# A change to a kernel

A Trainium2 kernel in raw Bass. Each change is traced through the code before it is run; then its result is given, and at the end why.

## The inputs

From the reference program:

~~~python
D_MODEL = 1024
BATCH = 1
SEQ = 512
DEPTH = 1
DEC_BATCH = 8
DEC_SEQ = 8
PAST_LEN = 2048
PAGE_SIZE = 128
HEAD_DIM = 64
A_WINDOWS = (128, 512, 2048)
A_DILATIONS = (1, 4, 16)
A_GROUPS = 3
A_HEADS_PER_GROUP = 4
A_HEADS = A_GROUPS * A_HEADS_PER_GROUP
A_OUT = A_HEADS_PER_GROUP * HEAD_DIM
B_HEADS = 8
B_OUT = B_HEADS * HEAD_DIM
Q_BLOCK = 128
ROPE_THETA = 10000.0
RMS_EPS = 1e-6
FORGET_BIAS = 2.0
N_EXPERT_GROUPS = 4
EXPERTS_PER_GROUP = 8
INNER_TOP_K = 2
EXPERT_HIDDEN = 256
IN_SPLITS = (A_HEADS * HEAD_DIM, A_HEADS * HEAD_DIM, A_HEADS * HEAD_DIM, B_OUT, B_OUT, B_OUT, B_HEADS, D_MODEL, D_MODEL)
IN_WIDTH = sum(IN_SPLITS)
kernel_name = 'hybrid_dilated_fox_hmoe_step'
~~~

The reference program's inputs, by name, type and shape:

~~~text
x_prompt: float32 [1, 512, 1024]
x_sample: float32 [8, 8, 1024]
cache_a1_kv: float32 [1, 8, 128, 2, 4, 64]
cache_a2_kv: float32 [1, 8, 512, 2, 4, 64]
cache_a3_kv: float32 [1, 8, 2048, 2, 4, 64]
cache_b_k: float32 [1, 160, 128, 8, 64]
cache_b_v: float32 [1, 160, 128, 8, 64]
cache_b_logf: float32 [1, 160, 128, 8]
page_table: int32 [8, 16]
c_prompt: float32 [1, 1024]
c_sample: float32 [8, 1024]
w_ada: float32 [1, 1024, 6144]
b_ada: float32 [1, 6144]
g_pre_mix: float32 [1, 1024]
g_post_mix: float32 [1, 1024]
g_pre_ffn: float32 [1, 1024]
g_post_ffn: float32 [1, 1024]
w_in: float32 [1, 1024, 5896]
b_f: float32 [1, 8]
w_pa: float32 [1, 256, 1024]
w_pb: float32 [1, 512, 1024]
w_o: float32 [1, 1024, 1024]
w_router_group: float32 [1, 1024, 4]
b_router_group: float32 [1, 4]
w_router_expert: float32 [1, 4, 1024, 8]
b_router_expert: float32 [1, 4, 8]
w_exp_gate: float32 [1, 4, 8, 1024, 256]
w_exp_up: float32 [1, 4, 8, 1024, 256]
w_exp_down: float32 [1, 4, 8, 256, 1024]
~~~

## The kernel

This version passes the check below. Parts that the changes do not touch are left out, as marked.

~~~python
import numpy as np
import concourse.bass as bass
from concourse import mybir
from concourse.alu_op_type import AluOpType as ALU
from contextlib import ExitStack
F32 = mybir.dt.float32
I32 = mybir.dt.int32
U32 = mybir.dt.uint32
ACT = mybir.ActivationFunctionType
AX = mybir.AxisListType.X
ds = bass.ds
P = 128
D = 1024
KD = D // P
SEQ, NSEQ, DEC = 512, 8, 8
NS = NSEQ * DEC
NT = SEQ + NS
HALF_D = D // 2
TILES = SEQ // P + 1
ROWS = [P] * (TILES - 1) + [NS]
PAST, PAGE = 2048, 128
PAGES = PAST // PAGE
POOL = 5 * NSEQ * PAGES // 4
HD = 64
GROUPS, AH, BH = 3, 4, 8
AW, BW = GROUPS * AH * HD, BH * HD
QA, KA, VA = 0, AW, 2 * AW
QB, KB, VB = 3 * AW, 3 * AW + BW, 3 * AW + 2 * BW
FL = 3 * AW + 3 * BW
QKV = FL + BH
CH = 8
CW = QKV // CH
ADA = 6 * D // 512
ADA_A = 4
# ... lines 35 to 43 left out
OVER = NT * TOPK // SLOTS
BLOCKS = EXPERTS + OVER
EXPERT_W = (2 * HID * D + HID * D) // P
GATE_UP, DOWN = slice(0, 2 * HID * D // P), slice(2 * HID * D // P, EXPERT_W)
W_SLOTS = 4
RING = 6
KV_RING = 6
RING_AT = VA + AH * HD
# ... lines 52 to 58 stand in the diff
    def __call__(self, ins):
        self.n += 1
        ins.then_inc(self.sem, 1)
        self.eng.wait_ge(self.sem, self.loop + self.n)
class Memory:
    def slot(self, u):
        return self.w[:, u * EXPERT_W:(u + 1) * EXPERT_W]
    def weights(self, b):
        return (self.slot(0), self.slot(2), self.slot(3), self.slot(1), self.turned[:, 0:EXPERT_W],
                self.mods[:, :, :].rearrange("p a n -> p (a n)"))[b % RING]
def build(nc, I, O):
    with ExitStack() as ctx:
        m = Memory()
        m.sb = lambda name, shape, dt=F32: ctx.enter_context(nc.sbuf_tensor(name, shape, dt))
# ... lines 73 to 80 left out
        m.hT = m.turned[:, 0:KD * NT].rearrange("p (k n) -> p k n", n=NT)
        prompt_o = m.turned[:, KD * NT:KD * NT + 6 * SEQ].rearrange("p (k n) -> p k n", n=SEQ)
        sample_o = m.turned[:, KD * NT + 6 * SEQ:].rearrange("p (k n) -> p k n", n=NS)
        m.oaT, m.obT, m.oaS, m.obS = prompt_o[:, 0:2, :], prompt_o[:, 2:6, :], sample_o[:, 0:2, :], sample_o[:, 2:6, :]
        m.in_mods = m.mods[:, :, :].rearrange("p a n -> p (a n)")
        m.ring = [m.qkv[:, i, RING_AT:RING_AT + GRANULE] for i in RING_TILES] + [m.in_mods[:, 2 * GRANULE:3 * GRANULE]]
        m.low = [m.qkv[:, i, 0:RING_AT] for i in range(TILES)]
        m.sc = m.spare[:, 0:2 * (PAST + NS)]
        m.sg = m.spare[:, 2 * (PAST + NS):2 * (PAST + NS) + 2 * KD * NS].rearrange("p (c b n) -> p c b n", b=2, n=NS)
        m.banks = [ctx.enter_context(nc.psum_tensor(f"bank{b}", [P, 512], F32)) for b in range(8)]
        m.h2 = nc.dram_tensor("h2", (NT, D), F32, kind="Internal").ap()
        m.y = nc.dram_tensor("y", (2 * TOPK * NT, D // 2), F32, kind="Internal").ap()
        m.terms = nc.dram_tensor("terms", (1 + NSEQ, 4 * D), F32, kind="Internal").ap()
# ... lines 94 to 100 left out
        m.wp_in, m.wo_in = [ctx.enter_context(nc.semaphore(n)) for n in ("w_p", "w_o")]
# ... lines 102 to 118 left out
        m.w_in = [ctx.enter_context(nc.semaphore(f"w_expert_in{u}")) for u in range(RING)]
# ... lines 120 to 131 left out
def constants():
# ... lines 133 to 136 left out
    pos[SEQ:NT] = PAST + np.tile(np.arange(DEC), NSEQ)
# ... lines 138 to 167 left out
    before = ((pg // PAGES == col // PAGES) & (pg < col)).astype(np.float32)
# ... lines 169 to 191 left out
def parts(i, width):
# ... lines 193 to 195 left out
def window_keys_in(eng, I, slot, arrived, u, g):
    name, t, t0 = window_of(g)
    n = min(t, 2)
    src = I[name][4 * u:4 * u + 4].rearrange("s (i c t) n -> (s i) t c n", c=4, t=t)[:, t0:t0 + n, :, 0:AH * HD]
    for x in range(n):
        dst = slot[:, x * 4 * AH * HD:(x + 1) * 4 * AH * HD].rearrange("p (c n) -> p c n", c=4)
        eng.dma_start(dst, src[:, x]).then_inc(arrived, 16)
def window_values_in(eng, I, slot, arrived, u, g):
    name, t, t0 = window_of(g)
    n = min(t, 2)
    for j in range(4):
        src = I[name][4 * u + j].rearrange("(p t) n -> p t n", t=t)[:, t0:t0 + n, AH * HD:2 * AH * HD]
        dst = slot[:, j * n * AH * HD:(j + 1) * n * AH * HD].rearrange("p (t n) -> p t n", t=n)
        eng.dma_start(dst, src).then_inc(arrived, 16)
def prompt_rows(O, m, g, part):
    keep, col = min(WIN[g], SEQ) // P, (KA, VA)[part]
    src = m.qkv[:, 4 - keep:4, col + g * AH * HD:col + (g + 1) * AH * HD]
# ... lines 213 to 217 left out
def ada_in(sp, I, m, x):
    g, k = x // KD, x % KD
    src = I["w_ada"][ADA_A + 4 * g:ADA_A + 4 * g + 4].rearrange("c p (k n) -> p c k n", k=KD)[:, :, k, :]
    sp.dma_start(m.ada_w[:, x % 2], src).then_inc(m.ada_in[x % 2], 16)
def phase_a(nc, I, O, m):
    with ExitStack() as ctx:
        sb = lambda name, shape, dt=F32: ctx.enter_context(nc.sbuf_tensor(name, shape, dt))
        used = []
        def sem(name):
            used.append(ctx.enter_context(nc.semaphore("a_" + name)))
            return used[-1]
        RING = 2
# ... lines 230 to 273 left out
        HALF = KD // 2
# ... lines 275 to 277 left out
        T, MODT = lambda i, b: m.banks[2 * (i % 2) + b], m.banks[6]
        @block.sync
        def _(sp):
            sp.dma_start(ct[:], I["cond"]).then_inc(cond, 16)
            for i in range(TILES):
                src = I["x_prompt"][i * P:(i + 1) * P, :] if i < last else I["x_sample"]
# ... lines 284 to 287 left out
            def piece(n):
                f, j = n // 4, n % 4
                src = I["w_ada"][0:ADA_A].rearrange("(t f) p (k n) -> p f t k n", f=2, k=KD)[:, f, :, 2 * j:2 * j + 2, :]
                sp.dma_start(piece_buf[n], src).then_inc(piece_in[SPOT[n]], 16)
            def half_chunk(f):
                cols = slice(HALF * CW * f, HALF * CW * (f + 1))
# ... lines 294 to 340 left out
        def _(pe):
# ... lines 342 to 350 left out
            def turn_mod(f):
# ... lines 352 to 354 left out
                for q in range(2):
                    at = slice(256 * f + q * P, 256 * f + (q + 1) * P)
# ... lines 357 to 526 left out
        def _(dve):
# ... lines 528 to 555 left out
            for f in range(2):
# ... lines 557 to 559 left out
                cols = MODT[:, 256 * f:256 * f + 256].rearrange("p (q s r) -> p q s r", q=2, s=4)
                nc.vector.tensor_copy(shT[:, HALF * f:HALF * f + HALF, :].rearrange("p (s q) r -> p q s r", q=2), cols[:, :, 0:2, 0:1 + NSEQ]).then_inc(cols_ok, 1)
                for s in range(2):
                    at = slice(HALF * f + 2 * s, HALF * f + 2 * s + 2)
# ... lines 564 to 638 left out
def phase_b(nc, I, O, m):
    with ExitStack() as ctx:
        sb = lambda name, shape, dt=F32: ctx.enter_context(nc.sbuf_tensor(name, shape, dt))
        def sem(name):
            m.finished.append(ctx.enter_context(nc.semaphore("b_" + name)))
            return m.finished[-1]
# ... lines 645 to 672 left out
        both = sb("bias_or_qk", [P, BH * SEQ + 4 * SEQ])
# ... lines 674 to 686 left out
        S = lambda e, b: m.banks[2 * (e % 2) + b]
# ... lines 688 to 713 left out
        def turned_to(kind, p, g, a):
            if kind == "b":
                return qk_b[:, p % 2, a, :], lambda bank: bank[:, :]
            dst = qk_a[:, p, 2 * g + a, :]
# ... lines 718 to 777 left out
        def _(pe):
# ... lines 779 to 785 left out
            def scores(e, n):
# ... lines 787 to 790 left out
                rows = lambda b: slice(64 * b, 64 * b + 64)
# ... lines 792 to 889 left out
        def _(act):
            def turn(kind, p, g):
# ... lines 892 to 894 left out
                dst, src = turned_to(kind, p, g, 0)
# ... lines 896 to 915 left out
            def outputs(n):
# ... lines 917 to 920 left out
                elif kind == "a":
# ... lines 922 to 925 left out
                    for b in range(2):
                        nc.scalar.activation(nat[n % 2][:, HD * b:HD * (b + 1)], OUT[:, HD * b:HD * (b + 1)], ACT.Copy,
                                             scale=den[:, 1, n, b:b + 1]).then_inc(nat_out, 1)
# ... lines 929 to 941 left out
        def _(dve):
            V = nc.vector
            def turn(kind, p, g):
# ... lines 945 to 947 left out
                dst, src = turned_to(kind, p, g, 1)
                V.tensor_copy(dst, src(S(at_front[turns[x]], 1))).then_inc(turn_d, 1)
# ... lines 950 to 1011 left out
            V.transpose(m.own_b[0:NS, 1], m.qkv[0:NS, 4, KB:KB + BW].rearrange("p (f j) -> p f j", j=32)).then_inc(own_t, 1)
            V.tensor_copy(m.vn[:, AW:AW + BW], m.qkv[0:NS, 4, VB:VB + BW]).then_inc(own_d, 1)
# ... lines 1014 to 1032 left out
def phase_c(nc, I, O, m):
    UNITS = [("a", 0), ("a", 1), ("b", 0), ("b", 1)]
    COUNT = [7, 7, PAGES, PAGES]
    STEPS = [(u, part, g) for u in range(len(UNITS)) for part in "kv" for g in range(COUNT[u])]
    N = len(STEPS)
    at = {x: n for n, x in enumerate(STEPS)}
# ... lines 1039 to 1041 left out
    AT = 13
    kind = lambda u: UNITS[u][0]
    own = lambda u: UNITS[u][1]
    TAIL, TAIL_SLOTS = 12, (4, 5, 0)
    slot_of = [n % KV_RING if n < N - TAIL else TAIL_SLOTS[(n - N + TAIL) % 3] for n in range(N)]
    before = [max((x for x in range(n) if slot_of[x] == slot_of[n]), default=None) for n in range(N)]
# ... lines 1048 to 1087 left out
    by_act = lambda x: uses[x][0] == "probs"
    act_num, dve_num = {}, {}
# ... lines 1090 to 1108 stand in the diff
        kt = m.in_mods[:, 0:2 * GRANULE].rearrange("p (u n) -> p u n", u=2)
        pt = sb("prob_t", [P, 2, 2, 4, 16, DEC])
# ... lines 1111 to 1113 left out
        mask_b, mask_a, own_head, fold_b, fold_a, to_b, to_a, one_seq = (consts[:, lo:hi] for lo, hi in zip(cuts[:-1], cuts[1:]))
        mask_b = mask_b.rearrange("p (u r) -> p u r", u=2)
        mask_a = mask_a.rearrange("p (u r) -> p u r", u=2)
        to_b = to_b.rearrange("p (h r) -> p h r", h=2)
# ... lines 1118 to 1124 stand in the diff
        dn = sb("denom", [P, 2, 2])
        one = sb("shares_of", [P, 2, 4])
# ... lines 1127 to 1139 stand in the diff
        cum = m.sc[:, 2048 + PAGE * BH:2048 + 2 * PAGE * BH].rearrange("p (h k) -> p h k", k=PAGE)
        early = bias[:].rearrange("p a n -> p (a n)")
        page_c = early[:, 0:PAGE + 2 * NS]
        pgt, seqof, tri8 = page_c[:, 0:PAGE], page_c[:, PAGE:PAGE + NS], page_c[0:NS, PAGE + NS:PAGE + 2 * NS]
# ... lines 1144 to 1148 left out
        ccum = nc.dram_tensor("c_past", (2, BH, 4, PAST), F32, kind="Internal").ap()
        page_in = [sem(f"page_in{x}") for x in range(KV_RING)]
# ... lines 1151 to 1162 stand in the diff
        S = lambda x: m.banks[x % 2]
        PB = lambda x: m.banks[2 + x % 2]
        GATE, BOTH = m.banks[4], m.banks[5]
# ... lines 1166 to 1181 left out
        def _(sp):
            ids = sorted(x.num for x in m.finished)
            assert ids == list(range(ids[0], ids[-1] + 1))
            sp.sem_clear(range(ids[0], ids[-1] + 1))
            def window(n):
# ... lines 1187 to 1198 stand in the diff
                if x >= 2:
                    sp.wait_ge(s_out, chunk_at[(u, 2 * (x - 2) + 1)] + 1)
                elif own(u):
                    sp.wait_ge(s_out, chunk_at[(u - 1, 2 * (x + 2) + 1)] + 1)
                for h in range(2):
# ... lines 1204 to 1225 stand in the diff
                        if t == (first + 4 * (x - 1) + 1 if x >= 2 else first - 4):
                            past_bias(u, x)
                if t == 13:
                    sp.wait_ge(terms, 3)
                    for j in range(4):
# ... lines 1231 to 1237 stand in the diff
            slots = EXPERT_W // D
            by_slot = m.slot(1).rearrange("p (k n) -> p k n", n=D)
            sp.wait_ge(v_used, v_num[N - 7] + 1)
            sp.dma_start(by_slot[:, 0:3, :], w_o[:, 0:3, :]).then_inc(m.wo_in, 16)
# ... lines 1242 to 1249 stand in the diff
            nc.gpsimd.memset(ones, 1.0).then_inc(ones_ok, 1)
            pool.wait_ge(pcol_in, 16)
            pool.indirect_dma_start(out=lf, out_offset=None, in_=I["cache_b_logf"],
                                    in_offset=bass.IndirectOffsetOnAxis(ap=pt_col[:, 0:1], axis=0)).then_inc(lf_in, 16)
            pool.dma_start(page_c, I["page_consts"]).then_inc(page_c_in, 16)
# ... lines 1255 to 1270 stand in the diff
            pool.wait_ge(v_used, len(v_num))
        @block.tensor
        def _(pe):
            def score(n):
# ... lines 1275 to 1277 left out
                bank, cols = S(x), kt[:, k_num[n] % 2, :]
# ... lines 1279 to 1313 left out
            def probs(x):
# ... lines 1315 to 1325 left out
                elif y < 8:
                    pe.wait_ge(ex, 2 + 2 * own(u) + y % 2 + 1)
                    for z in range(4):
                        lo = 512 * (y // 2)
                        rows = sc_b[:, y % 2, lo:lo + 512].rearrange("p (k c) -> p c k", c=4)[:, z]
# ... lines 1331 to 1335 left out
            def weigh(n):
# ... lines 1337 to 1341 left out
                if kind(u) == "a":
                    pe.wait_ge(p_act, act_num[use_of[("probs", u, g // 2)]] + 1)
                    cols = pt[:, g // 2 % 2, 0]
# ... lines 1345 to 1382 left out
            def fold(x):
# ... lines 1384 to 1389 left out
                else:
                    for z in range(4):
                        for s in range(4):
                            lo = 32 * z + DEC * s
                            mm = nc.tensor.matmul(PB(x)[:, lo:lo + DEC], osb[:, s, (z % 2) * P:(z % 2 + 1) * P],
# ... lines 1395 to 1403 left out
                    mm = nc.tensor.matmul(PB(x)[:, P + h * NS:P + (h + 1) * NS], totx[:, h, :], seqof, start=False, stop=True)
                mm.then_inc(p_done, 1)
# ... lines 1406 to 1431 stand in the diff
                for x in piece_at.get(t, []):
                    piece(*x)
# ... lines 1434 to 1440 left out
        def _(act):
            copy = lambda o, i: nc.scalar.activation(o, i, ACT.Copy)
            def copy_probs(x):
# ... lines 1444 to 1446 left out
                if kind(u) == "a" and y < 3:
                    if y >= 2 or u:
                        done = at[(u, "v", 2 * (y - 2) + 1)] if y >= 2 else at[(u - 1, "v", 6)]
                        act.wait_ge(v_used, v_num[done] + 1)
                    ins = copy(pt[:, y % 2, 0], by_seq(slice(0, P), 4))
                elif kind(u) == "a":
                    act.wait_ge(v_used, v_num[at[(u, "v", 3)]] + 1)
                    copy(pt[:, 1, 0, :, 0:4, :], by_seq(slice(0, P), 1))
                    ins = copy(pt_new[:], PB(x)[0:NS, P:4 * P].rearrange("p (c s q) -> p s c q", s=4, q=DEC))
                elif y < 8:
                    done = at[(u, "v", 4 * (y // 2 - 2) + 3)] if y >= 4 else at[(u - 1, "v", COUNT[u - 1] - 1)]
                    act.wait_ge(v_used, v_num[done] + 1)
                    ins = copy(pt[:, y // 2 % 2, y % 2], by_seq(slice(0, P), 4))
                else:
# ... lines 1461 to 1473 stand in the diff
                    act.wait_ge(mx, e + 1)
                    rows = sc_a[:, 0:AT * P + GROUPS * NS] if kind(u) == "a" else sc_b[:, h, :]
                    nc.scalar.activation(rows, rows, ACT.Exp, bias=nm[:, h:h + 1], accum_out=dn[:, h, 0:1]).then_inc(ex, 1)
            nc.scalar.preload_act_table_set("exp_and_others")
            for t in range(N + 1):
                for x in piece_at.get(t, []):
                    if x in sums:
                        gates(*x)
# ... lines 1482 to 1484 left out
                if t == 11:
                    act.wait_ge(pre, BH + 4)
                    for s in range(NSEQ):
                        act.dma_start(ccum[s // 4, :, s % 4, :].rearrange("h (g k) -> g h k", k=PAGE),
                                      lf[s * PAGES:(s + 1) * PAGES, :].rearrange("p (h k) -> p h k", k=PAGE)).then_inc(ccum_out, 16)
                for x in use_at.get((t, "after"), []):
                    if by_act(x):
                        copy_probs(x)
                if t + 1 < N and STEPS[t][1] == "k" and STEPS[t + 1][1] == "v":
# ... lines 1494 to 1500 stand in the diff
            act.wait_ge(ccum_out, 16 * NSEQ)
        @block.vector
        def _(dve):
            V = nc.vector
            def turn(n):
# ... lines 1506 to 1511 left out
                cols = kt[:, k_num[n] % 2, 0:f * ts * P].rearrange("p (f t i c) -> p t c f i", f=f, t=ts, c=4)
                rows = m.ring[slot_of[n]][:, 0:f * ts * P].rearrange("p (t c f j) -> p t c f j", t=ts, c=4, f=f)
# ... lines 1514 to 1518 left out
            def add_bias(u, c):
# ... lines 1520 to 1522 left out
                else:
                    dve.wait_ge(scored, k_num[at[(u, "k", min(2 * c + 1, COUNT[u] - 1))]] + 1)
                if c == 0 and u:
                    dve.wait_ge(p_done, max(n for n, y in enumerate(uses) if y[:2] == ("probs", u - 1)) + 1)
                if kind(u) == "a":
                    cols = slice(512 * c, 512 * c + (512 if c < 3 else P))
# ... lines 1529 to 1563 left out
            def out_rows(u):
                dve.wait_ge(p_dve, dve_num[use_of[("shares", u, 0)]] + 1)
                dve.wait_ge(v_used, v_num[at[(u, "v", COUNT[u] - 1)]] + 1)
# ... lines 1567 to 1602 left out
            def scaled_terms():
                dve.wait_ge(gain_in, 16 * 6)
                for lo, hi, a, plus in ((0, 64, 1, 0.0), (0, 64, 2, 1.0), (64, 128, 2, 0.0)):
                    rows = m.mod[lo:hi, a, :]
                    V.scalar_tensor_tensor(rows, rows, plus, gains[lo:hi, a - 1, :], ALU.add, ALU.mult).then_inc(terms, 1)
# ... lines 1608 to 1627 stand in the diff
                    if x[0] == "out":
# ... lines 1629 to 1652 left out
def phase_d(nc, I, O, m):
    with ExitStack() as ctx:
        sb = lambda name, shape, dt=F32: ctx.enter_context(nc.sbuf_tensor(name, shape, dt))
        sem = lambda name: ctx.enter_context(nc.semaphore("d_" + name))
        LW = NG + EXPERTS
        KEEP = EXPERT_W // D
        MORE = -(-NT // SLOTS) - 1
        LAST = TILES - 1
# ... lines 1661 to 1667 stand in the diff
        mixT = m.hT
        row = sb("mix_row", [P, D])
# ... lines 1670 to 1674 left out
        ss = sb("sums", [P, TILES, 8])
# ... lines 1676 to 1722 left out
        wp_in, wo_in = m.wp_in, m.wo_in
        x_in, con_in, term_in, rank_in = [sem(n) for n in ("rows", "const", "terms", "rank_consts")]
        h2_out = [sem(f"h2_out{b}") for b in range(2)]
        y_pe, y_out, mixed = [sem(n) for n in ("merge", "merge_read", "mixed")]
# ... lines 1727 to 1741 left out
        S, X = sems("main_", BUF), sems("more_", 1)
# ... lines 1743 to 1763 left out
        def gather(pool, s, p, at):
            pool.indirect_dma_start(out=m.hrow[part(p), p % 2, :], out_offset=None, in_=m.h2, in_offset=bass.IndirectOffsetOnAxis(ap=at, axis=0),
                                    bounds_check=NT - 1, oob_is_err=False).then_inc(s[f"gathered{p}"], 16)
        def scatter(pool, s, p, at):
            pool.indirect_dma_start(out=m.y, out_offset=bass.IndirectOffsetOnAxis(ap=at, axis=0), in_=y[:, p, :], in_offset=None,
                                    bounds_check=2 * TOPK * NT - 1, oob_is_err=False).then_inc(s[f"stored{p}"], 16)
# ... lines 1770 to 1848 left out
        def _(sp):
            def weights_in(e, b, half, arrived):
                sp.dma_start(m.weights(b)[:, half], e[:, half]).then_inc(arrived, 16)
            def expert_in(b):
                sp.dma_start(m.weights(b)[:, GATE_UP], I["w_exp"][b][:, GATE_UP]).then_inc(m.w_in[b], 16)
                sp.dma_start(m.weights(b)[:, DOWN], I["w_exp"][b][:, DOWN]).then_inc(m.down_in[b], 16)
            ids = sorted(x.num for x in m.sums_done)
            assert ids == list(range(ids[0], ids[-1] + 1))
            sp.sem_clear(range(ids[0], ids[-1] + 1))
# ... lines 1858 to 1861 left out
            sp.dma_start(m.mp[:].rearrange("p a n -> p (a n)"), m.terms[0, 0:3 * D].partition_broadcast(P)).then_inc(term_in, 16)
            for s in range(NSEQ):
                for h in range(2):
                    own = slice(h * NS + s * DEC, h * NS + (s + 1) * DEC)
                    src = m.terms[1 + s, 0:3 * D].rearrange("(a h n) -> h a n", a=3, h=2)[h]
                    sp.dma_start(m.ms[own], src.partition_broadcast(DEC)).then_inc(term_in, 16)
            sp.dma_start(wr[:].rearrange("p a n -> p (a n)"), I["w_r"]).then_inc(con_in, 16)
            sp.dma_start(br[:], I["b_r"].partition_broadcast(P)).then_inc(con_in, 16)
            for dst, name in ((iota, "iota"), (tok, "row_numbers"), (none, "no_row"), (later, "over_ids")):
                sp.dma_start(dst[:], I[name]).then_inc(con_in, 16)
# ... lines 1872 to 1875 left out
            sp.wait_ge(mixed, 2)
# ... lines 1877 to 1901 left out
            first = owner(slice(0, 1))
# ... lines 1903 to 1909 left out
            sp.dma_start(m.mp[:, 0, :], m.terms[0, 3 * D:4 * D].partition_broadcast(P)).then_inc(gate2_in, 16)
            for s in range(NSEQ):
                for h in range(2):
                    own = slice(h * NS + s * DEC, h * NS + (s + 1) * DEC)
                    src = m.terms[1 + s, 3 * D + h * HALF_D:3 * D + (h + 1) * HALF_D]
                    sp.dma_start(m.ms[own, 0, :], src.partition_broadcast(DEC)).then_inc(gate2_in, 16)
# ... lines 1916 to 1924 left out
            for h, (r, _) in enumerate(row_halves()):
                sp.dma_start(got[r, :, LAST, 0:HALF_D], by_half[h, SEQ:NT]).then_inc(picked_in[LAST], 16)
# ... lines 1927 to 1937 left out
            sp.wait_ge(m.s_keep, 16 * GROUPS * NSEQ)
        @block.tensor
        def _(pe):
            def mix(i, h, lo=0, hi=KD):
# ... lines 1942 to 1949 left out
            def mix_last():
                pe.wait_ge(mixed, 2)
# ... lines 1952 to 1987 left out
                    mm = nc.tensor.matmul(m.banks[2][0:ROWS[i], 0:LW], h2T[:, i % 2, k, 0:ROWS[i]], wr[:, k, :], start=k == 0, stop=k == KD - 1)
                mm.then_inc(lg_pe, 1)
# ... lines 1990 to 2002 stand in the diff
                mix(1, h)
            pe.wait_ge(con_in, 16 * CONST)
            strict, ones = rankc[:, 0:P], rankc[:, P:2 * P]
            def ranks(i, *pairs):
                for j, (consts, rows) in enumerate(pairs):
                    mm = nc.tensor.matmul(ranked(i), consts, rows, start=j == 0, stop=j == len(pairs) - 1)
                return mm
            def table(lo, hi, at, width, start=True, stop=True):
                for i in range(lo, hi):
# ... lines 2012 to 2071 left out
        def _(act):
            own = Link(act, act_own)
            def squares_of(i):
                if i == LAST:
                    act.wait_ge(wo_pe, 2 * LAST + len(LEFT))
                    act.wait_ge(filled, 3)
                    nc.scalar.activation(junk[:, 0:512], m.banks[4][:, :], ACT.Square, scale=1.0 / 32, accum_out=m.halves[:, 0, 0:1]).then_inc(pair_in, 1)
                    act.wait_ge(pair_out, 1)
                    own(nc.scalar.activation(ss[:, i, 3:4], m.banks[5][:, 0:1], ACT.Ln, bias=eps2[:, :]))
                    nc.scalar.activation(ss[:, i, 4:5], ss[:, i, 3:4], ACT.Exp, scale=-0.5).then_inc(rs, 1)
                    return
                rows = slice(0, ROWS[i])
# ... lines 2084 to 2089 left out
                nc.scalar.activation(ss[rows, i, 4:5], ss[rows, i, 3:4], ACT.Exp, scale=-0.5).then_inc(rs, 1)
            def squares_of_sum(i):
# ... lines 2092 to 2101 left out
                nc.scalar.activation(ss[:, i, 7:8], ss[:, i, 6:7], ACT.Exp, scale=-0.5).then_inc(rs, 1)
# ... lines 2103 to 2111 left out
            def softmaxes(batch, tiles):
                act.wait_ge(ex_in, 2 * batch + 1)
                nc.scalar.activation(z[:, tiles, :], z[:, tiles, :], ACT.Exp).then_inc(ex_out, 1)
                act.wait_ge(ex_in, 2 * batch + 2)
                nc.scalar.activation(f[:, 1, tiles], f[:, 0, tiles], ACT.Exp).then_inc(ex_out, 1)
# ... lines 2117 to 2157 left out
            def weighted(n):
# ... lines 2159 to 2161 left out
                nc.scalar.activation(got[:, 0, i, c], got[:, 0, i, c], ACT.Copy, scale=m.wt[:, i, 0:1]).then_inc(weighed, 1)
# ... lines 2163 to 2229 left out
        def _(dve):
# ... lines 2231 to 2249 left out
            def residual(i):
                rows = slice(0, ROWS[i])
# ... lines 2252 to 2280 left out
            def logits(i):
                rows = slice(0, ROWS[i])
# ... lines 2283 to 2338 left out
            def slots(lo, hi, n):
                T, wide = slice(lo, hi), hi - lo
                dve.wait_ge(rank_pe, n)
                dve.wait_ge(x_ok, LAST if hi < TILES else TILES)
# ... lines 2343 to 2354 left out
            rank, e, at0, q, blk, slot = (g[:, k, :, :] for k in range(6))
            flat = lambda x: x.rearrange("p c i -> p (c i)")
            def table_out(rows, places, at, width, n):
                dve.wait_ge(tab_pe, n)
                V.tensor_scalar(rows, m.banks[7][0:SLOTS, at:at + width], NO_ROW, None, ALU.add)
                V.tensor_scalar(places, m.banks[7][:, at + width:at + 2 * width], no_place[:], None, ALU.add).then_inc(tab_ok, 1)
# ... lines 2361 to 2446 left out
            dve.wait_ge(gate2_in, 16 * (1 + 2 * NSEQ))
# ... lines 2448 to 2469 left out
def kernel(**inputs):
    import concourse.bacc as bacc
    from concourse.bass_utils import run_bass_kernel_spmd as run
    a = {k: np.asarray(v) for k, v in inputs.items()}
    c = np.ascontiguousarray
    def tiles(w, parts):
# ... lines 2476 to 2487 stand in the diff
    down = wed.reshape(EXPERTS, HID // P, P, D).transpose(0, 2, 1, 3).reshape(EXPERTS, P, -1)
    ins = {
        "x_prompt": a["x_prompt"][0], "x_sample": a["x_sample"].reshape(NS, D),
# ... lines 2491 to 2508 stand in the diff
    }
    KVW = 2 * AH * HD
    outs = {
        "y_prompt": (SEQ, D), "y_sample": (NS, D),
        **{f"a{g + 1}_prompt": (min(WIN[g], SEQ), KVW) for g in range(GROUPS)},
        **{f"a{g + 1}_sample": (NSEQ, BUFROWS[g], KVW) for g in range(GROUPS)},
        "bk_prompt": (SEQ, BW), "bk_sample": (NS, BW), "bv_prompt": (SEQ, BW), "bv_sample": (NS, BW),
        "blogf_prompt": (SEQ, BH), "blogf_sample": (NS, BH),
    }
    nc = bacc.Bacc("TRN2", target_bir_lowering=False, num_devices=1)
    arrays, I, O = {}, {}, {}
    for name, arr in ins.items():
        arrays["in_" + name] = arr = c(arr)
        I[name] = nc.dram_tensor("in_" + name, arr.shape, mybir.dt.from_np(arr.dtype), kind="ExternalInput").ap()
    for name, shape in outs.items():
# ... lines 2524 to 2537 left out
~~~

## The check

Each version is built for the chip and then run in the instruction-level simulator with its race detector on. The run must end, and the outputs must be finite and agree with the reference within bounds. A version can fail by a data race, a semaphore race, a deadlock, NaN or inf, wrong values, a read of memory that it has not written, or a refusal by the build. The simulator fills memory that was never written with NaN and refuses most reads of bytes that still belong to an earlier tile. The race detector takes semaphore waits and drains, with what follows from them, as order. Queue order serves between TensorE's matmuls and transposes, except in the row-tile case below; on another engine it does not order a compute instruction's write after an earlier compute instruction's read, whatever the distance. It also counts as data races, when nothing orders them, two engines on one PSUM bank and 32-partition quadrant, reads included; two matmuls from different row tiles of one tiling mode into one bank and quadrant; and two Pool instructions in which different Q7 cores both read or both write the same 16 partitions, the cores being counted from each operand's start partition. A wait on an engine's compute instruction covers its earlier compute instructions. Most reads of SBUF or PSUM bytes last written under another tensor's name are refused, padding included.

## Change 1, to the kernel above

~~~diff
--- before.py
+++ after.py
@@ -52,7 +52,6 @@
 RING_TILES = (4, 0, 1, 2, 3)
 GRANULE = 2048
 QF, BF = AW // 32, BW // 32
-MIX_W = 2 * KD * P + 6 * P
 class Link:
     def __init__(self, eng, sem):
         self.eng, self.sem, self.n, self.loop = eng, sem, 0, 0
@@ -1090,19 +1089,25 @@
     for x in range(len(uses)):
         (act_num if by_act(x) else dve_num)[x] = len(act_num) if by_act(x) else len(dve_num)
     use_of = {x: n for n, x in enumerate(uses)}
+    PAIRS = KD // 2
     pieces = []
-    for c in range(KD):
-        for h in range(2):
-            pieces += [("gate", c, h, b, k0) for b in range(2) for k0 in (0, 4)] + [("out", c, h, 0, 0)]
-        pieces.append(("sample", c, 0, 0, 0))
+    for p in range(PAIRS):
+        parts = [(c, h) for c in (2 * p, 2 * p + 1) for h in range(2)]
+        for c, h in parts:
+            pieces += [("gate", c, h, 0, 0), ("gate", c, h, 0, 4)]
+        pieces.append(("sample", 2 * p, 0, 0, 0))
+        for c, h in parts:
+            pieces += [("gate", c, h, 1, 0), ("gate", c, h, 1, 4), ("out", c, h, 0, 0)]
+        pieces.append(("sample", 2 * p, 0, 1, 0))
     FIRST, END = 3, 80
     piece_at = {}
     for n, x in enumerate(pieces):
         piece_at.setdefault(FIRST + n * (END - FIRST) // len(pieces), []).append(x)
+    step_of = {x: t for t, xs in piece_at.items() for x in xs}
     items = [x[1:3] for x in pieces if x[0] == "out"]
-    sums = [x for x in pieces if x[0] == "sample" or (x[0] == "gate" and x[3:] == (1, 4))]
-    sum_of = {(x[0], *x[1:3]): n for n, x in enumerate(sums)}
-    chunk_end = {c: max(t for t, xs in piece_at.items() if any(x[1] == c for x in xs)) for c in range(KD)}
+    sums = [x for x in pieces if x[0] == "sample" or (x[0] == "gate" and x[4] == 4)]
+    sum_of = {x[0:4]: n for n, x in enumerate(sums)}
+    sums_by = lambda p, b: sum_of[("sample", 2 * p, 0, b)] + 1
     with ExitStack() as ctx:
         sb = lambda name, shape, dt=F32: ctx.enter_context(nc.sbuf_tensor(name, shape, dt))
         sem = lambda name: ctx.enter_context(nc.semaphore("c_" + name))
@@ -1118,7 +1123,7 @@
         new_bias = sb("new_bias", [P, 2, 2, NS])
         bias = sb("bias", [P, 4, 512])
         kept = sb("mixed", [P, 2, 512])
-        pg_k, pg_v = sb("key_pages", [P, 2 * PAGES], I32), sb("value_pages", [P, 4 * NSEQ], I32)
+        key_rows, value_rows = sb("key_rows", [P, 2 * PAGES], I32), sb("value_rows", [P, 4 * NSEQ], I32)
         run_id, pt_col = sb("run_ids", [P, 1], I32), sb("pages_col", [P, 1], I32)
         mx9 = sb("chunk_max", [P, 2, 9])
         nm = sb("neg_max", [P, 2])
@@ -1127,13 +1132,14 @@
         share = sb("shares", [P, 4])
         wmask = m.low[4][:, 0:AT * P]
         osb = m.own_b[:, :, :, :].rearrange("p a f q -> p (a f q)").rearrange("p (s n) -> p s n", s=4)
+        page_ids = osb[:, 0, 0:NSEQ * PAGES].bitcast(I32)
         sc_a = m.sc
         sc_b = m.sc.rearrange("p (h n) -> p h n", h=2)
-        buf = [m.low[2 * b] for b in range(2)], [m.low[2 * b + 1] for b in range(2)]
-        gate_w = [[even[:, 0:KD * P].rearrange("p (k n) -> p k n", n=P), odd[:, 0:KD * P].rearrange("p (k n) -> p k n", n=P)]
-                  for even, odd in zip(*buf)]
-        wp = [even[:, KD * P:].rearrange("p (k n) -> p k n", n=P) for even in buf[0]]
-        th, tm = m.low[1][:, KD * P:KD * P + 512], m.low[3][:, KD * P:KD * P + 512]
+        slices = [m.low[i][:, 256 * x:256 * (x + 1)] for i in range(4) for x in range(7)]
+        gate_w = [slices[0:8], slices[8:16]]
+        wp_a, wp_b = slices[16:18], slices[18:22]
+        th_a = {x: slices[22 + x] for x in range(4)}
+        th_b = slices[26:28]
         flat_wa = m.wa[:].rearrange("p u f q -> p (u f q)")
         mix = [kept[:, 0], kept[:, 1], *(flat_wa[:, 512 * x:512 * (x + 1)] for x in range(3)), *(m.low[4][:, 512 * x:512 * (x + 1)] for x in range(3))]
         lf = m.sc[:, 2048:2048 + PAGE * BH]
@@ -1151,12 +1157,12 @@
         arrived = lambda n: (page_in if kind(STEPS[n][0]) == "b" else m.kv_in)[slot_of[n]]
         pages_in, pcol_in, con_in, page_c_in, lf_in, ccum_out = [sem(n) for n in ("pages", "pages_col", "const", "page_const", "logf", "ccum")]
         bias_in = [sem(f"bias{x}") for x in range(4)]
-        gate_in = [sem(f"gate_w{x}") for x in range(2)]
+        gate_in, wp_in = [sem(f"gate_w{b}") for b in range(2)], sem("merge_w")
         gain_in, terms, terms_out = sem("gains"), sem("terms"), sem("terms_out")
         turned, scored, new_scored, s_out = [sem(n) for n in ("keys_turned", "scored", "new_scored", "score_out")]
         mx, ex, rd, shares_of, share_ok, v_used, o_out = [sem(n) for n in ("max", "exp", "recip", "shares_of", "share_ok", "v_used", "o_out")]
         p_done, p_act, p_dve = sem("pair_bank_filled"), sem("pair_bank_act"), sem("pair_bank_dve")
-        gate_pe, out_pe, th_ok, tm_ok, mixed, moved = [sem(n) for n in ("gate_sums", "out_sums", "tanh", "gated", "mixed", "mix_moved")]
+        gate_pe, out_pe, th_ok, gated, mixed, moved = [sem(n) for n in ("gate_sums", "out_sums", "tanh", "gated", "mixed", "mix_moved")]
         ones_ok, scan, lasts, off_ok, pre, idx_ok = [sem(n) for n in ("ones", "scan", "last_keys", "offsets", "prefix", "indices")]
         m.sums_done = [ones_ok, scan, lasts, off_ok, pre, idx_ok]
         block = ctx.enter_context(nc.Block(no_gpsimd_drain=True))
@@ -1187,12 +1193,22 @@
                 u, part, g = STEPS[n]
                 slot_free(sp, n)
                 (window_keys_in if part == "k" else window_values_in)(sp, I, m.ring[slot_of[n]], arrived(n), own(u), g)
-            def gate_weights(c):
-                if c >= 2:
-                    sp.wait_ge(out_pe, 2 * (c - 2) + 2)
-                    sp.wait_ge(gate_pe, 3 * (c - 2) + 3)
-                sp.dma_start(buf[0][c % 2], I["w_gate_mix"][c][:, 0:RING_AT]).then_inc(gate_in[c % 2], 16)
-                sp.dma_start(buf[1][c % 2][:, 0:KD * P], I["w_gate_mix"][c][:, RING_AT:MIX_W]).then_inc(gate_in[c % 2], 16)
+            def gate_weights(p, b):
+                if p:
+                    sp.wait_ge(gate_pe, sums_by(p - 1, b))
+                src = I["w_gates"][2 * b + p // 2].rearrange("p (k n) -> p k n", k=KD)[:, :, (p % 2) * 256:(p % 2 + 1) * 256]
+                for lo, hi in ((0, 7), (7, 8)) if b == 0 else ((0, 6), (6, 8)):
+                    dst = m.low[(8 * b + lo) // 7][:, (8 * b + lo) % 7 * 256:((8 * b + lo) % 7 + hi - lo) * 256]
+                    sp.dma_start(dst.rearrange("p (k n) -> p k n", n=256), src[:, lo:hi, :]).then_inc(gate_in[b], 16)
+            def merge_weights(p):
+                if p:
+                    sp.wait_ge(out_pe, 4 * p)
+                cols = slice(256 * p, 256 * (p + 1))
+                for name, lo, hi in (("w_pa", 16, 18), ("w_pb", 18, 21), ("w_pb", 21, 22)):
+                    dst = m.low[lo // 7][:, lo % 7 * 256:(lo % 7 + hi - lo) * 256].rearrange("p (k n) -> p k n", n=256)
+                    first = lo - 16 if name == "w_pa" else lo - 18
+                    src = I[name].rearrange("p (k n) -> p k n", n=D)[:, first:first + hi - lo, cols]
+                    sp.dma_start(dst, src).then_inc(wp_in, 16)
             def past_bias(u, x):
                 if (own(u), x) == (0, 0):
                     sp.wait_ge(ccum_out, 16 * NSEQ)
@@ -1204,22 +1220,26 @@
                     src = ccum[own(u), 4 * h:4 * h + 4, :, 512 * x:512 * (x + 1)].rearrange("h s k -> (h s) k")
                     b = 2 * (x % 2) + h
                     sp.dma_start(bias[:, b, :], src.unsqueeze(1).to_broadcast([16, DEC, 512])).then_inc(bias_in[b], 16)
-            sp.dma_start(pt_col[:], I["page_list"]).then_inc(pcol_in, 16)
+            sp.dma_start(pt_col[:], I["page_table"].rearrange("a n -> n a")).then_inc(pcol_in, 16)
             window(KV_RING - 1)
-            gate_weights(0)
+            gate_weights(0, 0)
             for j in range(4):
                 sp.dma_start(wmask[32 * j:32 * j + 32, :], I["mask_window"]).then_inc(con_in, 16)
             sp.dma_start(consts[:], I["sample_consts"]).then_inc(con_in, 16)
-            gate_weights(1)
-            for dst, name in ((pg_k, "key_pages"), (pg_v, "value_pages"), (run_id, "run_ids")):
-                sp.dma_start(dst[:], I[name]).then_inc(pages_in, 16)
+            gate_weights(0, 1)
+            merge_weights(0)
+            sp.dma_start(page_ids, I["page_table"].rearrange("a n -> (a n)").partition_broadcast(P)).then_inc(pages_in, 16)
+            sp.dma_start(run_id[:], I["run_ids"]).then_inc(pages_in, 16)
             for t in range(N):
                 n = t + KV_RING - 1
                 if KV_RING <= n < N and kind(STEPS[n][0]) == "a":
                     window(n)
-                for c in range(2, KD):
-                    if t == chunk_end[c - 2] + 1:
-                        gate_weights(c)
+                for p in range(1, PAIRS):
+                    for b in range(2):
+                        if t == step_of[("sample", 2 * p - 2, 0, b, 0)] + 1:
+                            gate_weights(p, b)
+                    if t == step_of[("out", 2 * p - 1, 1, 0, 0)] + 1:
+                        merge_weights(p)
                 for u in (2, 3):
                     first = at[(u, "k", 0)]
                     for x in range(4):
@@ -1231,7 +1251,7 @@
                         sp.dma_start(m.terms.rearrange("r (a j n) -> r a j n", a=2, j=4)[:, :, j, :],
                                      m.mod[32 * j:32 * j + 1 + NSEQ, 1:3, :]).then_inc(terms_out, 16)
             sp.wait_ge(mixed, 2 * KD)
-            sp.wait_ge(gate_pe, 3 * KD)
+            sp.wait_ge(gate_pe, len(sums))
             sp.wait_ge(v_used, max(v_num[n] for n in v_num if slot_of[n] in (1, 2, 3)) + 1)
             sp.wait_ge(turned, len(k_num))
             w_o = I["w_o"].rearrange("p (k n) -> p k n", n=D)
@@ -1242,8 +1262,8 @@
             sp.dma_start(by_slot[:, 3:slots, :], w_o[:, 3:slots, :]).then_inc(m.wo_in, 16)
             rest = m.turned[:, KD * NT:KD * NT + (KD - slots) * D].rearrange("p (k n) -> p k n", n=D)
             sp.dma_start(rest, w_o[:, slots:KD, :]).then_inc(m.wo_in, 16)
-            sp.dma_start(m.slot(0).rearrange("p (c n) -> p c n", c=KD),
-                         I["w_gate_mix"][:, :, KD * P:RING_AT].rearrange("c p n -> p c n")).then_inc(m.wp_in, 16)
+            sp.dma_start(m.slot(0)[:, 0:2 * D], I["w_pa"]).then_inc(m.wp_in, 16)
+            sp.dma_start(m.slot(0)[:, 2 * D:6 * D], I["w_pb"]).then_inc(m.wp_in, 16)
             sp.wait_ge(terms_out, 64)
         @block.gpsimd
         def _(pool):
@@ -1255,16 +1275,17 @@
             for j, a, name, half in ((0, 0, "g_post_mix", 0), (1, 0, "g_post_mix", 1), (0, 1, "g_pre_ffn", 0), (1, 1, "g_pre_ffn", 1),
                                      (2, 1, "g_post_ffn", 0), (3, 1, "g_post_ffn", 1)):
                 pool.dma_start(gains[32 * j:32 * j + 32, a, :], I[name][512 * half:512 * half + 512].partition_broadcast(32)).then_inc(gain_in, 16)
-            pool.wait_ge(idx_ok, 2)
+            pool.wait_ge(idx_ok, 8)
+            by_run = lambda name: I[name].rearrange("a (i c) n -> (a i) (c n)", c=4)
             for n, (u, part, g) in enumerate(STEPS):
                 if kind(u) == "a":
                     continue
                 slot_free(pool, n)
                 if part == "k":
-                    rows, src = pg_k[:, PAGES * own(u) + g:PAGES * own(u) + g + 1], I["cache_b_k"]
+                    rows, src = key_rows[:, PAGES * own(u) + g:PAGES * own(u) + g + 1], by_run("cache_b_k")
                 else:
                     x = 4 * (4 * own(u) + g % 4) + g // 4
-                    rows, src = pg_v[:, x:x + 1], I["cache_b_v"]
+                    rows, src = value_rows[:, x:x + 1], by_run("cache_b_v")
                 pool.indirect_dma_start(out=m.ring[slot_of[n]], out_offset=None, in_=src,
                                         in_offset=bass.IndirectOffsetOnAxis(ap=rows, axis=0)).then_inc(arrived(n), 16)
             pool.wait_ge(lf_in, 16)
@@ -1406,26 +1427,32 @@
             def piece(what, c, h, b, k0):
                 if what == "out":
                     i = items.index((c, h))
-                    pe.wait_ge(tm_ok, i)
+                    pe.wait_ge(wp_in, 48 * (c // 2 + 1))
+                    pe.wait_ge(gated, 2 * i)
+                    cols, tokens = slice(c % 2 * P, (c % 2 + 1) * P), slice(256 * h, 256 * h + 256)
                     for k in range(2):
-                        nc.tensor.matmul(BOTH[:, 0:256], wp[c % 2][:, 4 + k, :], m.oaT[:, k, 256 * h:256 * h + 256], start=k == 0, stop=k == 1)
+                        nc.tensor.matmul(BOTH[:, 0:256], wp_a[k][:, cols], m.oaT[:, k, tokens], start=k == 0, stop=k == 1)
                     for k in range(4):
-                        mm = nc.tensor.matmul(BOTH[:, 256:512], wp[c % 2][:, k, :], m.obT[:, k, 256 * h:256 * h + 256], start=k == 0, stop=k == 3)
+                        mm = nc.tensor.matmul(BOTH[:, 256:512], wp_b[k][:, cols], m.obT[:, k, tokens], start=k == 0, stop=k == 3)
                     mm.then_inc(out_pe, 1)
                     return
-                pe.wait_ge(gate_in[c % 2], 32 * (c // 2 + 1))
+                pe.wait_ge(gate_in[b], 32 * (c // 2 + 1))
                 if what == "sample":
-                    pe.wait_ge(th_ok, sum_of[("sample", c, 0)])
-                    for b in range(2):
+                    n = sum_of[("sample", c, h, b)]
+                    pe.wait_ge(th_ok, n)
+                    for j in range(2):
+                        at = n % 2 * 256 + j * NS
                         for k in range(KD):
-                            mm = nc.tensor.matmul(GATE[:, b * NS:(b + 1) * NS], gate_w[c % 2][b][:, k, :], m.hT[:, k, SEQ:NT], start=k == 0, stop=k == KD - 1)
+                            mm = nc.tensor.matmul(GATE[:, at:at + NS], gate_w[b][k][:, j * P:(j + 1) * P], m.hT[:, k, SEQ:NT], start=k == 0, stop=k == KD - 1)
                     mm.then_inc(gate_pe, 1)
                     return
-                pe.wait_ge(th_ok, sum_of[("gate", c, h)])
+                n = sum_of[("gate", c, h, b)]
+                if k0 == 0 and n:
+                    pe.wait_ge(th_ok, n)
                 for k in range(k0, k0 + 4):
-                    mm = nc.tensor.matmul(GATE[:, 256 * b:256 * b + 256], gate_w[c % 2][b][:, k, :], m.hT[:, k, 256 * h:256 * h + 256],
-                                          start=k == 0, stop=k == KD - 1)
-                if (b, k0) == (1, 4):
+                    mm = nc.tensor.matmul(GATE[:, n % 2 * 256:(n % 2 + 1) * 256], gate_w[b][k][:, c % 2 * P:(c % 2 + 1) * P],
+                                          m.hT[:, k, 256 * h:256 * h + 256], start=k == 0, stop=k == KD - 1)
+                if k0 == 4:
                     mm.then_inc(gate_pe, 1)
             use_pe = {"probs": probs, "shares": shares, "fold": fold, "totals": totals}
             for t in range(N + 1):
@@ -1461,13 +1488,18 @@
                     ins = copy(pt_new[:, :, 0:8, :], by_seq(slice(0, NS), 2))
                 ins.then_inc(p_act, 1)
             def gates(what, c, h, b, k0):
-                n = sum_of[(what, c, h)]
+                n = sum_of[(what, c, h, b)]
                 act.wait_ge(gate_pe, n + 1)
+                at = n % 2 * 256
                 if what == "sample":
-                    nc.scalar.activation(m.sg[:, c], GATE[:, 0:2 * NS].rearrange("p (b n) -> p b n", b=2), ACT.Tanh, scale=0.5).then_inc(th_ok, 1)
-                else:
-                    act.wait_ge(tm_ok, items.index((c, h)))
-                    nc.scalar.activation(th, GATE[:, :], ACT.Tanh, scale=0.5).then_inc(th_ok, 1)
+                    nc.scalar.activation(m.sg[:, c:c + 2, b, :], GATE[:, at:at + 2 * NS].rearrange("p (c n) -> p c n", c=2), ACT.Tanh, scale=0.5).then_inc(th_ok, 1)
+                    return
+                i = items.index((c, h))
+                if b == 0 and i >= 4:
+                    act.wait_ge(mixed, i - 3)
+                elif b and i >= 2:
+                    act.wait_ge(mixed, i - 1)
+                nc.scalar.activation(th_b[i % 2] if b else th_a[i % 4], GATE[:, at:at + 256], ACT.Tanh, scale=0.5).then_inc(th_ok, 1)
             def exps(u):
                 for h in range(1 if kind(u) == "a" else 2):
                     e = u if kind(u) == "a" else 2 + 2 * own(u) + h
@@ -1494,7 +1526,7 @@
                     exps(STEPS[t][0])
                 if t == max(piece_at) + 2:
                     act.wait_ge(mixed, 2 * KD)
-                    act.wait_ge(gate_pe, 3 * KD)
+                    act.wait_ge(gate_pe, len(sums))
                     for c in range(KD):
                         copy(m.hT[:, c, 0:SEQ], mix[c]).then_inc(moved, 1)
             act.wait_ge(moved, KD)
@@ -1608,20 +1640,22 @@
             def mixing(c, h):
                 i = items.index((c, h))
                 dve.wait_ge(out_pe, i + 1)
-                dve.wait_ge(th_ok, sum_of[("gate", c, h)] + 1)
-                if i:
-                    dve.wait_ge(mixed, i)
+                dve.wait_ge(th_ok, sum_of[("gate", c, h, 1)] + 1)
                 if c in (2, 5) and h == 0:
                     dve.wait_ge(scored, k_num[at[(1, "k", 6)]] + 1)
                     dve.wait_ge(s_out, chunk_at[(1, 3)] + 1)
-                V.scalar_tensor_tensor(tm, th, 1.0, BOTH[:, :], ALU.add, ALU.mult).then_inc(tm_ok, 1)
-                dve.wait_ge(tm_ok, i + 1)
-                V.tensor_tensor(mix[c][:, 256 * h:256 * h + 256], tm[:, 0:256], tm[:, 256:512], ALU.add).then_inc(mixed, 1)
+                for b, th in enumerate((th_a[i % 4], th_b[i % 2])):
+                    V.scalar_tensor_tensor(th, th, 1.0, BOTH[:, 256 * b:256 * (b + 1)], ALU.add, ALU.mult).then_inc(gated, 1)
+                dve.wait_ge(gated, 2 * i + 2)
+                V.tensor_tensor(mix[c][:, 256 * h:256 * h + 256], th_a[i % 4], th_b[i % 2], ALU.add).then_inc(mixed, 1)
             use_dve = {"shares": shares, "fold": out_cols, "totals": past_sums}
             turn(0)
-            dve.wait_ge(pages_in, 16 * 3)
-            for pages in (pg_k, pg_v):
-                V.tensor_scalar(pages[:], pages[:], 32.0, run_id[:, 0:1], ALU.mult, ALU.add).then_inc(idx_ok, 1)
+            dve.wait_ge(pages_in, 16 * 2)
+            for j in range(4):
+                rows = slice(32 * j, 32 * j + 32)
+                for dst, ids in ((key_rows, page_ids[rows].rearrange("p (u s g) -> p u s g", u=2, s=4)[:, :, j, :]),
+                                 (value_rows, page_ids[rows].rearrange("p (s x g) -> p s x g", s=NSEQ, x=4)[:, :, :, j])):
+                    V.tensor_scalar(dst[rows].rearrange("p (a b) -> p a b", a=ids.shape[1]), ids, 32.0, run_id[rows, 0:1], ALU.mult, ALU.add).then_inc(idx_ok, 1)
             dve.wait_ge(con_in, 16 * 5)
             for t in range(N + 1):
                 for x in piece_at.get(t, []):
@@ -1661,7 +1695,7 @@
         MAIN = EXPERTS + 1
         BUF = 4
         NO_ROW, NO_PLACE = 8191.0, 16384.0
-        wp = m.slot(0).rearrange("p (c n) -> p c n", c=KD)
+        wp = m.slot(0).rearrange("p (k n) -> p k n", n=D)
         wo_first = m.slot(1).rearrange("p (k n) -> p k n", n=D)
         wo_rest = m.turned[:, KD * NT:KD * NT + (KD - KEEP) * D].rearrange("p (k n) -> p k n", n=D)
         tmp = m.spare[:, 0:2 * 4 * 2 * NS].rearrange("p (u n) -> p u n", u=2)
@@ -1990,13 +2024,13 @@
             pe.wait_ge(wo_in, 16 * 3)
             for h in range(2):
                 mix(0, h)
-            pe.wait_ge(wp_in, 16)
+            pe.wait_ge(wp_in, 32)
             for c in range(KD):
-                at = c % 4 * 2 * NS
+                at, cols = c % 4 * 2 * NS, slice(c * P, (c + 1) * P)
                 for k in range(2):
-                    nc.tensor.matmul(m.banks[c // 4][:, at:at + NS], wp[:, c, (4 + k) * P:(5 + k) * P], m.oaS[:, k, :], start=k == 0, stop=k == 1)
+                    nc.tensor.matmul(m.banks[c // 4][:, at:at + NS], wp[:, k, cols], m.oaS[:, k, :], start=k == 0, stop=k == 1)
                 for k in range(4):
-                    mm = nc.tensor.matmul(m.banks[c // 4][:, at + NS:at + 2 * NS], wp[:, c, k * P:(k + 1) * P], m.obS[:, k, :], start=k == 0, stop=k == 3)
+                    mm = nc.tensor.matmul(m.banks[c // 4][:, at + NS:at + 2 * NS], wp[:, 2 + k, cols], m.obS[:, k, :], start=k == 0, stop=k == 3)
                 if c % 4 == 3:
                     mm.then_inc(y_pe, 1)
             for h in range(2):
@@ -2476,12 +2510,10 @@
         k, n = w.shape
         w = w.reshape(k // P, P, parts, n // parts)
         return c(w.transpose(2, 1, 0, 3)).reshape(parts, P, -1)
-    pages = a["page_table"].astype(np.int32)
     cond = np.zeros((32, D), np.float32)
     cond[0], cond[1:1 + NSEQ] = a["c_prompt"][0], a["c_sample"]
     w_in = a["w_in"][0]
     gates = w_in[:, QKV:]
-    by_chunk = lambda w: w.reshape(-1, P, KD, P).transpose(2, 1, 0, 3).reshape(KD, P, -1)
     weg, weu, wed = (a[n][0].reshape(EXPERTS, *a[n].shape[-2:]) for n in ("w_exp_gate", "w_exp_up", "w_exp_down"))
     gu = np.stack([weg.reshape(EXPERTS, KD, P, 2, HID // 2), weu.reshape(EXPERTS, KD, P, 2, HID // 2)], axis=4)
     gu = gu.transpose(0, 2, 1, 3, 4, 5).reshape(EXPERTS, P, -1)
@@ -2491,18 +2523,15 @@
         "cond": cond.reshape(32, KD, P).transpose(2, 1, 0),
         "w_ada": tiles(a["w_ada"][0], ADA),
         "b_ada": a["b_ada"][0].reshape(ADA // 4, 4, 512).transpose(1, 0, 2),
-        "w_qkv": tiles(w_in[:, :QKV], CH), "w_gate_mix": np.concatenate([by_chunk(w) for w in (gates[:, :D], a["w_pb"][0], a["w_pa"][0], gates[:, D:])], axis=2),
-        "b_f": a["b_f"][0],
+        "w_qkv": tiles(w_in[:, :QKV], CH), "w_gates": tiles(gates, 4), "b_f": a["b_f"][0],
         "g_pre_mix": a["g_pre_mix"][0], "g_post_mix": a["g_post_mix"][0],
         "g_pre_ffn": a["g_pre_ffn"][0], "g_post_ffn": a["g_post_ffn"][0],
-        "w_o": tiles(a["w_o"][0], 1)[0],
+        "w_pa": tiles(a["w_pa"][0], 1)[0], "w_pb": tiles(a["w_pb"][0], 1)[0], "w_o": tiles(a["w_o"][0], 1)[0],
         "w_r": tiles(np.concatenate([a["w_router_group"][0], a["w_router_expert"][0].transpose(1, 0, 2).reshape(D, EXPERTS)], axis=1), 1)[0],
         "b_r": np.concatenate([a["b_router_group"][0], a["b_router_expert"][0].reshape(-1)]),
         "w_exp": np.concatenate([gu, down], axis=2),
-        "page_list": pages.reshape(-1, 1),
-        "key_pages": np.repeat(pages.reshape(2, 4, PAGES).transpose(1, 0, 2).reshape(4, 2 * PAGES), 32, axis=0),
-        "value_pages": np.repeat(pages.reshape(NSEQ, 4, 4).transpose(2, 0, 1).reshape(4, 4 * NSEQ), 32, axis=0),
-        "cache_b_k": a["cache_b_k"][0].reshape(POOL * 32, 4 * BW), "cache_b_v": a["cache_b_v"][0].reshape(POOL * 32, 4 * BW),
+        "page_table": a["page_table"].reshape(1, -1).astype(np.int32),
+        "cache_b_k": a["cache_b_k"][0].reshape(POOL, PAGE, BW), "cache_b_v": a["cache_b_v"][0].reshape(POOL, PAGE, BW),
         "cache_b_logf": a["cache_b_logf"][0].reshape(POOL, PAGE * BH),
         **{f"cache_a{g + 1}": a[f"cache_a{g + 1}_kv"][0].reshape(NSEQ, BUFROWS[g], -1) for g in range(GROUPS)},
         **constants(),
~~~

### Trace

1. Hunks in order.
- `MIX_W` is removed.
- `pieces` is regrouped by pair `p`. `sums` now holds each `k0 == 4` gate piece and both samples. `step_of` and `sums_by` are new.
- `key_rows` and `value_rows` replace `pg_k` and `pg_v`. `page_ids` is an I32 view of `m.own_b`.
- `m.low[0..3]` is cut into 28 `slices` of 256 columns for `gate_w`, `wp_a`, `wp_b`, `th_a`, `th_b`.
- Semaphores `wp_in` and `gated` are new; `tm_ok` goes.
- Sync queue: `gate_weights(p, b)`, `merge_weights(p)`, page table loads, final wait on `len(sums)`, two DMAs on `m.wp_in`.
- Pool: `idx_ok` wait becomes 8; the `by_run` views.
- PE `piece`, ACT `gates` and DVE `mixing` use halves of `GATE` (bank 4) and `BOTH` (bank 5).
- DVE computes the row indices.
- Phase d reads the new `wp` layout after 32.
- The host passes `w_gates`, `w_pa`, `w_pb`, `page_table`.

2. Layout. `RING_AT = 1536 + 256 = 1792 = 7 × 256`, so 28 slices fit exactly. Gate b=0 covers slices 0..6 in `low[0]` and slice 7 in `low[1][0:256]`. Gate b=1 covers slices 8..13 in `low[1][256:1792]` and 14..15 in `low[2][0:512]`. The merge loads take 16..17, 18..20 (to column 1792 of `low[2]`) and 21 (`low[3][0:256]`). Tanh buffers 22..27 fill the rest of `low[3]`. `w_gates[2*b + p//2]` with columns `(p%2)*256` selects gate columns `1024b + 256p`, which matches chunks `2p` and `2p+1`.

3. Counts. Each pair has 8+1+12+1 = 22 pieces, 88 in all, and 10 sums, 40 in all. For p=0 the sums are 0..3 (b=0), 4 (sample), 5..8 (b=1), 9 (sample). `sums_by(0,0) = 5` and `sums_by(0,1) = 10`, and the sample is the last reader of each `gate_w[b]`. `out_pe >= 4p` covers all `wp` reads of the earlier pair. `gate_in[b]` gains 32 per pair and `wp_in` gains 48, as the PE waits expect. Can a later load fill an earlier count? The load for p waits on PE work that itself followed the wait for p-1, so each threshold is the full outstanding total. `m.wp_in` gains 32, equal to the phase d wait.

4. `GATE`, PE against ACT. The Trainium skill, "PSUM — Partial Sum Buffer", states that two engines collide on one bank and quadrant even at disjoint columns. Sum n starts after `pe.wait_ge(th_ok, n)`, so tanh n-1 has finished. ACT reads sum n after `gate_pe >= n + 1`, and sum n+1 waits `th_ok >= n + 1`. The `k0 == 4` piece follows its `k0 == 0` piece on PE. For n=0 the wait is skipped, where the old value was 0. Between `k0=0` and `k0=4` of a sum nothing else starts a group in bank 4. The two sample groups are sequential, and `start` clears bits, not data.

5. `BOTH`. Out i waits `gated >= 2i`, which covers both PSUM reads of mixing i-1. Mixing i waits `out_pe >= i + 1`. Each `scalar_tensor_tensor` takes one PSUM input and writes SBUF in place, which is legal.

6. Tanh buffers. `th_a[i%4]` is rewritten at i=4 after `mixed >= 1`, the add of item 0; at i=15 after `mixed >= 12`, item 11. `th_b[i%2]` is rewritten at i=2 after `mixed >= 1`; at i=15 after `mixed >= 14`, item 13. DVE reads after `th_ok` for the b=1 sum, which covers the earlier b=0 tanh on ACT. The add waits `gated >= 2i + 2`. The removed `dve.wait_ge(mixed, i)` guarded the shared `tm`, which no longer exists; DVE's in-place write of item i follows the tanh, which followed `mixed`. Deadlock? The b=1 tanh of item i needs mixing i-2, whose out piece is issued earlier; the b=0 tanh needs the earlier pair only.

7. Indices. The table is 128 entries, index `(4u+s)*16 + g`. The key view at `s=j` gives shape [32,2,16] into 32 columns, column `16u+g`, as Pool reads. The value view gives [32,8,4] at page `4x+j`, column `4s+x`, matching the old `transpose(2,0,1)`. All operands start at partition `32j`. Eight increments meet `idx_ok >= 8`; two DMAs give `pages_in = 32`. `by_run` yields rows `a*32+i` of width 2048, the old reshape.

8. `page_ids` write. `page_ids = osb[:, 0, 0:128].bitcast(I32)` starts at byte 0 of `m.own_b` on all 128 partitions, inside `own_b[:, 0]`. Who else uses `m.own_b`? Phase b writes `V.transpose(m.own_b[0:NS, 1], ...)` from the sample keys at `KB`. These are the new tokens' turned rows, produced for the decode scoring of phase c. The `fold` step reads the same tensor as `osb[:, s, ...]` later. So phase b writes the tensor, and it becomes `osb` only afterwards.

9. Is index 0 of `own_b` live when the DMA lands? If its last two dims match the source, `f = 16` and `j = 32`, each `a` holds 512 columns and `osb` spans at least two of them. Index 1 holds keys. The printed lines show no write of index 0 and no read of `own_b` in `score`; lines 950 to 1011 and 1279 to 1313 are left out. What the printed lines do show is that the DMA sits at the head of the sync queue. Before it stand `window(5)`, `gate_weights(0, ·)` and `merge_weights(0)`, whose waits are skipped for p=0. No printed wait places it after any PE read in phase c. If index 0 holds the sample queries, the page numbers replace 128 of their columns before units 2 and 3 score. Page numbers below 160 read as fp32 are subnormals, finite and near zero.

10. What orders that DMA against later accesses? DVE waits `pages_in >= 32` before its loop. Every later key step needs `turn` on DVE, so PE scoring of units 2 and 3 follows the DMA through `turned`. A clobber would therefore give wrong values, not a race.

11. `page_ids` read against the later `osb` write. The eight DVE reads increment `idx_ok`. `out_rows(u)` waits `p_dve` for a later DVE compute instruction, and a wait on an engine's compute instruction covers its earlier compute instructions. That closes the write after read, should `out_rows` be the writer of `osb`.

12. Phase d. `wp[:, k, cols]` for k in 0..1 is `w_pa` and `wp[:, 2 + k, cols]` is `w_pb`, within 6 × 1024 = `EXPERT_W`. `m.sg[:, c:c+2, b, :]` receives [2, 64] per sample sum, filling all 8 × 2 slots.

13. Weighing. The semaphore counts, bank handovers and slices close on printed lines. The open place is the early `page_ids` DMA into `m.own_b`: its overlap with live phase b data is not shown, since the printed write goes to index 1 and the view begins in index 0. No fault is established by the printed lines. The riskiest new access that can be closed is the PE write of sum n into bank 4 beside the ACT read of sum n-1, closed by `pe.wait_ge(th_ok, n)`. The forecast is a pass, with wrong values from step 9 as the main alternative.

Verdict before the run: it passes the check (chance of passing: 57 in 100).

### Result

The version passed the check. It also gave the right result on a Trainium2 chip.

## Why change 1 passed

A near version failed with a data race:

~~~text
PsumBankConflict: PSUM bank conflict (core 0): Activation READ(bank4) and the earlier PE WRITE(bank4) both use PSUM bank 4, partitions 0-31, and nothing orders them: the earlier instruction is PE instruction #1256 and engine Activation is only synchronized with PE instructions through #1245.
Prior Instruction I-3455 :  PE Matmult out=[dt.float32@bank4_set+256:[[512, 128], [1, 256]]] in=[dt.float32@turned_set+1408:[[8064, 128], [1, 256]], dt.float32@w_all_set+512:[[24576, 128], [1, 128]]] start_tensor_calc=False stop_tensor_calc=False tile_size=(128, 128) tile_position=(0, 0) 
[cut]
~~~

From that version to this one:

~~~diff
--- before.py
+++ after.py
@@ -1440,6 +1440,5 @@
                 if what == "sample":
                     n = sum_of[("sample", c, h, b)]
-                    if n >= 2:
-                        pe.wait_ge(th_ok, n - 1)
+                    pe.wait_ge(th_ok, n)
                     for j in range(2):
                         at = n % 2 * 256 + j * NS
@@ -1449,6 +1448,6 @@
                     return
                 n = sum_of[("gate", c, h, b)]
-                if k0 == 0 and n >= 2:
-                    pe.wait_ge(th_ok, n - 1)
+                if k0 == 0 and n:
+                    pe.wait_ge(th_ok, n)
                 for k in range(k0, k0 + 4):
                     mm = nc.tensor.matmul(GATE[:, n % 2 * 256:(n % 2 + 1) * 256], gate_w[b][k][:, c % 2 * P:(c % 2 + 1) * P],
~~~

The weakest place is `GATE`, bank 4. The change makes consecutive sums alternate between its halves (`n % 2 * 256`). The deciding rule comes from the Trainium skill, "PSUM — Partial Sum Buffer": two engines on one bank and quadrant collide even at disjoint columns. The message agrees.

The near version treated the halves as a double buffer. `pe.wait_ge(th_ok, n - 1)` covers tanh n-2 only, and sum 1 had no wait at all. PE could therefore write sum n while ACT read sum n-1.

In the message, I-3455 writes `bank4_set+256`, an odd sum. It reads `turned_set+1408`, and 1408 = 2 × 576 + 256 gives k=2, h=1. With weights at +512, likely slice 2, this fits the b=0 gate piece, likely sum 1 against the tanh of sum 0. That tanh waits only `act.wait_ge(gate_pe, n + 1)` for its own sum.

In the passing version `pe.wait_ge(th_ok, n)` holds sum n until tanh n-1 has finished, for gate pieces (`if k0 == 0 and n`) and samples alike. The `k0 == 4` piece follows in TensorE queue order. The sample wait has the same gap in the near version, but the message does not name it. The near version on a chip: not run.

The trace in hindsight. Steps 4 and 13 decided it. They applied the bank and quadrant rule and named `pe.wait_ge(th_ok, n)` as the line that closes the riskiest access, the wait that the near version weakened.

Steps 9 to 11 rested on left-out lines: the shape and readers of `m.own_b`, the waits in `score`, and the writer of `osb`. Step 4's claim that nothing else starts a group in bank 4 also leans on unprinted PE code. The result settles step 9's doubt: the early `page_ids` DMA drew no race report, and the values were right in the simulator and on the chip.

To carry over. When a change alternates matmul outputs between two column halves of one PSUM bank and another engine reads each half by itself, check that each new group waits for that engine's read of the immediately preceding half, the second group included. Disjoint columns of one bank and quadrant do not form a double buffer.
